# A change to a kernel

A Trainium2 kernel in raw Bass. Each change is traced through the code before it is run; then its result is given, and at the end why.

## The inputs

From the reference program:

~~~python
D_MODEL = 2048
BATCH = 1
SEQ = 256
DEPTH = 1
D_MIX = D_MODEL
CONV_WIDTH = D_MIX // 4
CONV_GROUPS = 4
CONV_GROUP_DIM = CONV_WIDTH // CONV_GROUPS
CONV_K = 3
ATTN_HEAD_DIM = 64
ATTN_HEADS = (D_MIX // 4) // ATTN_HEAD_DIM
ATTN_KV_HEADS = 2
ATTN_WIDTH = ATTN_HEADS * ATTN_HEAD_DIM
ATTN_KV_WIDTH = ATTN_KV_HEADS * ATTN_HEAD_DIM
WINDOW = 128
ATTN_BLOCK = 128
GDN_HEAD_DIM = 128
GDN_WIDTH = D_MIX - CONV_WIDTH - ATTN_WIDTH
GDN_HEADS = GDN_WIDTH // GDN_HEAD_DIM
GDN_CONV_K = 4
GDN_CHUNK = 64
D_FF = 4 * D_MODEL
EPS = 1e-6
IN_SPLITS = (CONV_WIDTH, CONV_WIDTH, CONV_WIDTH,
             ATTN_WIDTH, ATTN_KV_WIDTH, ATTN_KV_WIDTH,
             GDN_WIDTH, GDN_WIDTH, GDN_WIDTH, GDN_WIDTH,
             GDN_HEADS, GDN_HEADS)
D_IN = sum(IN_SPLITS)
kernel_name = "hybrid_parallel_heads_conv_swa_gdn"
_drawn_inputs = setup_inputs
def setup_inputs(seed: int = 0) -> dict:
    key = jax.random.key(seed)
    ks = jax.random.split(key, 18)
    f32 = jnp.float32
    def nrm(k, shape, scale):
        return jax.random.normal(k, shape, f32) * scale
    def gain(k, shape):
        return 1.0 + 0.05 * jax.random.normal(k, shape, f32)
    dt = jnp.exp(jax.random.uniform(ks[12], (DEPTH, GDN_HEADS), f32, math.log(1e-3), math.log(1e-1)))
    return {
        "x": nrm(ks[0], (BATCH, SEQ, D_MODEL), 1.0),
        "norm1_g": gain(ks[1], (DEPTH, D_MODEL)),
        "w_in": nrm(ks[2], (DEPTH, D_MODEL, D_IN), D_MODEL ** -0.5),
        "conv_w": nrm(ks[3], (DEPTH, CONV_K, CONV_WIDTH), CONV_K ** -0.5),
        "conv_out_g": gain(ks[4], (DEPTH, CONV_WIDTH)),
        "q_norm_g": gain(ks[5], (DEPTH, ATTN_HEAD_DIM)),
        "k_norm_g": gain(ks[6], (DEPTH, ATTN_HEAD_DIM)),
        "attn_sinks": nrm(ks[7], (DEPTH, ATTN_HEADS), 1.0),
        "attn_out_g": gain(ks[8], (DEPTH, ATTN_WIDTH)),
        "gdn_conv_w": nrm(ks[9], (DEPTH, GDN_CONV_K, 3 * GDN_WIDTH), GDN_CONV_K ** -0.5),
        "gdn_A_log": jnp.log(jax.random.uniform(ks[10], (DEPTH, GDN_HEADS), f32, 1.0, 16.0)),
        "gdn_dt_bias": dt + jnp.log(-jnp.expm1(-dt)),
        "gdn_norm_g": gain(ks[11], (DEPTH, GDN_HEAD_DIM)),
        "w_out": nrm(ks[13], (DEPTH, D_MIX, D_MODEL), D_MIX ** -0.5),
        "norm2_g": gain(ks[14], (DEPTH, D_MODEL)),
        "w_up": nrm(ks[15], (DEPTH, D_MODEL, D_FF), D_MODEL ** -0.5),
        "w_down": nrm(ks[16], (DEPTH, D_FF, D_MODEL), D_FF ** -0.5),
    }
def setup_inputs(seed=0):
    import zlib
    import numpy as np
    out = dict(_drawn_inputs(seed))
    spreads = {}
    factors = {'conv_out_g': 2.78, 'attn_sinks': 64.0, 'attn_out_g': 2.87, 'gdn_norm_g': 2.981}
    for name, (base, spread) in spreads.items():
        noise = np.random.default_rng([zlib.crc32(name.encode()), seed]).standard_normal(out[name].shape)
        drawn = base * np.exp(spread * noise) if base else spread * noise
        out[name] = __import__('jax').numpy.asarray(drawn.astype(out[name].dtype))
    for name, factor in factors.items():
        out[name] = (out[name] * factor).astype(out[name].dtype)
    return out
~~~

## The kernel

This version passes the check below. Parts that the changes do not touch are left out, as marked.

~~~python
from contextlib import ExitStack
from math import log
import concourse.bass as bass
from concourse import mybir
F32 = mybir.dt.float32
F32R = mybir.dt.float32r
ALU = mybir.AluOpType
ACT = mybir.ActivationFunctionType
AX_X = mybir.AxisListType.X
P = 128
EPS = 1e-6
NEG = -1e30
LOWEST = -3e38
LN_EXP = "natural_log_exp_and_others"
SILU = "silu_and_others"
def build(nc, x, norm1_g, w_in, conv_w, conv_out_g, q_norm_g, k_norm_g, attn_sinks, attn_out_g,
          gdn_conv_w, gdn_A_log, gdn_dt_bias, gdn_norm_g, w_out, norm2_g, w_up, w_down, out):
    S, D = x.shape[1], x.shape[2]
    FF = w_up.shape[2]
    MT = S // P
    KT = D // P
    NB = 512
    CT = NB // P
    KPC = 2
    CPB = KT // KPC
    RING = 4
    AHEAD = 3
    assert S == 256 and D == 2048 and FF % NB == 0 and MT == 2
    CONV_W = D // 4
    HA, DA = attn_sinks.shape[1], q_norm_g.shape[1]
    KV = 2
    HG, DG = gdn_A_log.shape[1], gdn_norm_g.shape[1]
    GDN_W = HG * DG
    assert DG == P and 2 * DA == P and HG == 8 and HA == 8 and CONV_W == NB and HA * DA == NB
    AT_Q = 3 * CONV_W
    AT_K = AT_Q + HA * DA
    KVW = 2 * KV * DA
    GD_Q = AT_K + KVW
    GD_K, GD_V, GD_Z = GD_Q + GDN_W, GD_Q + 2 * GDN_W, GD_Q + 3 * GDN_W
    GD_B = GD_Q + 4 * GDN_W
    BA = 2 * HG
    BLOCKS = [("kv", AT_K), ("aq", AT_Q),
# ... lines 43 to 46 left out
    NBLK = len(BLOCKS)
    AT_KV, AT_AQ, AT_CC, AT_CX, AT_CB, AT_Z = 0, 1, 8, 9, 10, 11
    QUADS = [1, 0, 2, 3]
    CPG = CT // KPC
    NCB = D // NB
    C_OUT = NBLK * CPB
    C_MLP = C_OUT + len(QUADS) * NCB * CPG
    C_LAST_QUAD = C_MLP - NCB * CPG
    FB = FF // NB
    C_LOOP = C_MLP + CPB
    PER = CPB + NCB * CPG
    TURNS = FB - 1
    C_LAST = C_LOOP + PER * TURNS
    CHUNKS = C_LAST + NCB * CPG
    G_MLP = len(QUADS) * NCB
    assert PER % RING == 0 and C_LOOP % RING == 0
    A_KV = CPB + 1
    A_Q = 2 * CPB
    A_HEADS = A_Q + 3
    A_STEPS = 8
    A_NORM = A_HEADS + KV * A_STEPS
    GDN_START = [5 * CPB + 6, 5 * CPB + 6 + 28]
    SILU_AT = [5 * CPB + 2, 8 * CPB + 2]
    LEVELS = 7
    HP = P // 2
    def after(b):
        return CPB * (b + 1)
    with ExitStack() as ctx:
        def sb(name, shape, dt=F32):
            return ctx.enter_context(nc.sbuf_tensor(name, shape, dt))
        def sem(name):
            return ctx.enter_context(nc.semaphore(name))
# ... lines 79 to 84 left out
        mix_hi = sb("mix_hi", [P, KT, S], F32R)
        mix_lo = sb("mix_lo", [P, KT, S], F32R)
        qkv = [[sb(f"gdn_{n}{b}", [P, CT, S]) for n in "kqv"] for b in range(2)]
        tok = sb("tok", [P, MT, NB])
        fm_a = sb("fm_a", [P, CT, S])
# ... lines 90 to 121 left out
        main = ctx.enter_context(nc.psum_tensor("main", [P, 2, MT, NB], F32))
        side = ctx.enter_context(nc.psum_tensor("side", [P, 4, NB], F32))
        N1, N2, CW, CO, AO, GN, QG, KG = KT + 23, 0, KT, KT + 12, KT + 16, KT + 20, KT + 21, KT + 22
        NROWS_B = KG + 1
        GC_TILES = 3 * GDN_W // P
        raw_loaded = [sem(f"raw_loaded{i}") for i in range(RING)]
        hi_ready, lo_ready, chunk_done = sem("hi_ready"), sem("lo_ready"), sem("chunk_done")
# ... lines 129 to 136 left out
        h_turned, h_hi_ready, h_lo_ready = (sem(n) for n in ("h_turned", "h_hi_ready", "h_lo_ready"))
# ... lines 138 to 149 left out
        z_silu, z_prod = sem("z_silu"), sem("z_prod")
# ... lines 151 to 161 left out
        hid_relu, hid_turned, hid_sq, hid_hi, hid_lo = (sem(n) for n in (
            "hid_relu", "hid_turned", "hid_sq", "hid_hi", "hid_lo"))
# ... lines 164 to 169 left out
        def flat(t):
            return t.rearrange("p a b -> p (a b)")
        def pair_ps(i):
            return main[:, i].rearrange("p m n -> p (m n)")
        def side_ps(i):
            return side[:, 2 * i:2 * i + 2].rearrange("p m n -> p (m n)")
        def tiles(t, n):
            return t.rearrange("p (a b) -> p a b", a=n)
        def over(t, n):
            return t.unsqueeze(1).to_broadcast([P, n, t.shape[1]])
        def along(t, w):
            return t.unsqueeze(2).to_broadcast([P, t.shape[1], w])
        att_k = buf[1][:, 0:NB]
        vals = tiles(buf[1][:, NB:NB + MT * KV * DA], MT)
        p1 = tiles(buf[2][:], 4)
        p0 = tiles(half[0][:], 4)
        def turn_ps(which, j):
            if which == 0:
                return (side_ps(0), pair_ps(1), side_ps(1), side_ps(0))[j]
            return side_ps(1)
        def block_ps(b):
            return side_ps(0) if b == NBLK - 1 else pair_ps(b % 2)
        def tap(b, k, t):
            first = {"gq": 0, "gk": HG, "gv": 2 * HG}[BLOCKS[b][0]]
            return k * GC_TILES + first + CT * ((b - 2) // 3) + t
        def raw_value(c):
            return 16 * (c // RING + 1) + 16 * min(c // RING + 1, CPB // RING)
        block = ctx.enter_context(nc.Block())
        @block.sync
        def _(sp):
            def load(c, slot, src):
                if c is not None:
                    sp.wait_ge(lo_ready, c)
                sp.dma_start(raw[:, slot], src).then_inc(raw_loaded[slot], 16)
            for c in range(C_OUT):
                b, k = c // CPB, c % CPB
                kind, col = BLOCKS[b]
                rows = slice(KPC * k, KPC * (k + 1))
                if c < NCB:
                    sp.dma_start(x_sb[:, :, c * NB:(c + 1) * NB],
                                 x_dram[:, :, c * NB:(c + 1) * NB]).then_inc(x_loaded[c], 16)
                free = c - RING + 1 if c >= RING else None
                if kind == "kv":
                    if free is not None:
                        sp.wait_ge(lo_ready, free)
                    sp.dma_start(raw[:, c % RING, :, 0:KVW],
                                 win_v[:, rows, col:col + KVW]).then_inc(raw_loaded[c % RING], 16)
                    sp.dma_start(raw[:, c % RING, :, KVW:KVW + BA],
                                 win_v[:, rows, GD_B:GD_B + BA]).then_inc(raw_loaded[c % RING], 16)
                else:
                    load(free, c % RING, win_v[:, rows, col:col + NB])
# ... lines 221 to 241 left out
            for n in range(NCB):
                sp.wait_ge(group_added, G_MLP + NCB * (FB - 1) + n + 1)
                sp.dma_start(out_dram[:, :, n * NB:(n + 1) * NB],
                             x_sb[:, :, n * NB:(n + 1) * NB]).then_inc(out_stored, 16)
            sp.wait_ge(out_stored, 16 * NCB)
        N_CONST = 16 + 3 * (LEVELS - 1)
        @block.gpsimd
        def _(pool):
            steps = [0]
            def step(ins):
                steps[0] += 1
                ins.then_inc(const_step, 1)
                pool.wait_ge(const_step, steps[0])
            def where(t, base, pattern, mult, fill, op=ALU.is_ge):
                step(pool.affine_select(out=t, in_=t, compare_op=op, fill=fill, base=base,
                                        pattern=pattern, channel_multiplier=mult))
# ... lines 258 to 292 left out
            for b in range(2):
# ... lines 294 to 302 left out
                pool.tensor_tensor(tiles(buf[0][:], units), tiles(buf[0][:], units),
                                   along(flat(gcum[:, h]), P), ALU.subtract).then_inc(gdn_rm2, 1)
                pool.wait_ge(gdn_AT, b + 1)
                pool.tensor_tensor(tiles(buf[1][:], units), tiles(buf[4], units),
                                   over(level[:, 0], units), ALU.mult).then_inc(gdn_tmp, 1)
                pool.wait_ge(gdn_tmp, b + 1)
                pool.tensor_tensor(tiles(buf[7], units), over(ident[:], units),
                                   tiles(buf[1][:], units), ALU.subtract).then_inc(gdn_MT0, 1)
                for l in range(1, LEVELS - 1):
                    if l == 1:
# ... lines 313 to 320 left out
        def _(act):
            def hi(loaded, slot, n=NB, used=None):
                act.wait_ge(raw_loaded[slot], loaded)
                if used is not None:
                    act.wait_ge(chunk_done, used)
                act.activation(w_hi[:, slot, :, 0:n], raw[:, slot, :, 0:n], ACT.Copy).then_inc(hi_ready, 1)
            def hi_of(c):
                if c < CHUNKS:
                    hi(raw_value(c), c % RING, KVW + BA if c < CPB else NB, c - RING + 1 if c >= RING else None)
            def inverse_root(ps, tmp, scale, waited, value, ln_sem, out_sem, bias=0.0):
                act.wait_ge(waited, value)
                act.activation(tmp, ps, ACT.Ln, scale=scale, bias=eps_col[:, 0:1]).then_inc(ln_sem, 1)
                act.wait_ge(ln_sem, value)
                act.activation(tmp, tmp, ACT.Exp, scale=-0.5, bias=bias).then_inc(out_sem, 1)
            def square(which, n):
                q = which * NCB + n
                if which == 0:
                    act.wait_ge(x_loaded[n], 16)
                else:
                    act.wait_ge(group_added, G_MLP - NCB + n + 1)
                if q > 0:
                    act.wait_ge(ss_act, q)
                act.activation(fm_a[:, 0:2].rearrange("p a b -> p (a b)"), x_sb[:, 0, n * NB:(n + 1) * NB],
                               ACT.Square, accum_out=ss[:, 0, n:n + 1]).then_inc(ss_act, 1)
            def scale_of_tokens(which):
                act.wait_ge(ssum_ready, which + 1)
                act.activation(rstd[:], ssum[:], ACT.Ln, scale=1.0 / D, bias=eps_col[:, 0:1]).then_inc(rstd_ln, 1)
                act.wait_ge(rstd_ln, which + 1)
                act.activation(rstd[:], rstd[:], ACT.Exp, scale=-0.5).then_inc(rstd_ready, 1)
            def piece(which, j):
                act.wait_ge(h_turned, which * NCB + j + 1)
                ps = turn_ps(which, j)
                for t in range(CT):
                    k = CT * j + t
                    g = (N2 if which else N1) + k
                    last = act.activation(h_hi[:, k], ps[:, t * S:(t + 1) * S], ACT.Copy, scale=cols_b[:, g:g + 1])
                last.then_inc(h_hi_ready, 1)
            def mixed(order, first, src, gain, waited, value):
                act.wait_ge(waited, value)
                if gain is None:
                    act.activation(mix_hi[:, first:first + CT], src[:], ACT.Copy).then_inc(mix_hi_ready, 1)
                    return
                for t in range(CT):
                    last = act.activation(mix_hi[:, first + t], src[:, t], ACT.Copy,
                                          scale=cols_b[:, gain + t:gain + t + 1])
                last.then_inc(mix_hi_ready, 1)
            def copy_block(b):
                act.wait_ge(chunk_done, after(b))
                if b == 0:
                    act.wait_ge(rstd_ready, 1)
                for m in range(MT):
                    ps, scale = main[:, b % 2, m], rstd[:, m:m + 1]
                    if b == AT_KV:
                        keys = ps[:, 0:KV * DA].rearrange("p (k d) -> p k d", d=DA)
# ... lines 375 to 377 left out
                        act.activation(vals[:, m], ps[:, KV * DA:KVW], ACT.Copy, scale=scale)
                        last = act.activation(ba[:, m], ps[:, KVW:KVW + BA], ACT.Copy, scale=scale)
                    else:
                        last = act.activation(tok[:, m], ps, ACT.Copy, scale=scale)
                last.then_inc(blk_copied, 1)
            def side_work(c):
                for b in range(NBLK):
                    if c == after(b):
                        copy_block(b)
                for n in range(NCB):
                    if c == C_LAST_QUAD + CPG * n + CPG - 1:
                        square(1, n)
                    if c == C_LAST_QUAD + CPG * n + CPG + 2:
                        piece(1, n)
                if c == C_MLP + 3:
                    scale_of_tokens(1)
                if c == A_KV + 1:
                    act.wait_ge(blk_turned, 1)
                    act.activation(buf[4][:, 0:NB], pair_ps(0)[:, 0:NB], ACT.Square).then_inc(att_sq, 1)
                if c == A_KV + 2:
                    inverse_root(side[:, 0], buf[4][:, 0:NB], 1.0 / DA, att_sum, 1, att_ln, att_rs)
                if c == A_KV + 3:
                    act.wait_ge(gate_dve, 3)
                    act.activation(sc[3][:], sc[0][:], ACT.Exp)
                    act.activation(sc[4][:], sc[2][:], ACT.Exp)
# ... lines 403 to 460 left out
                if c == after(AT_CC) + 1:
                    act.wait_ge(blk_turned, AT_CC + 1)
                    act.activation(flat(fm_a[:]), pair_ps(AT_CC % 2), ACT.Copy).then_inc(cm_a, 1)
                if c == after(AT_CX) + 2:
                    act.wait_ge(cm_prod, 1)
# ... lines 466 to 480 left out
                for i in range(2):
                    b = AT_Z + i
                    if c == after(b) + 1:
                        act.wait_ge(blk_turned, b + 1)
                        if i == 1:
                            act.wait_ge(mix_lo_ready, 3)
                        act.activation(flat(fm_a[:]), block_ps(b), ACT.Silu).then_inc(z_silu, 1)
                    if c == after(b) - (3, 2)[i]:
                        act.preload_act_table_set(SILU)
# ... lines 490 to 493 left out
                if c == GDN_START[1] + 26:
                    act.wait_ge(gdn_o1ps, 2)
                    act.wait_ge(gdn_r1, 2)
                    act.dma_start(x_sb[:], x_dram).then_inc(x_back, 16)
            def gdn(i, s):
                k_t, q_t, v_t = qkv[i]
                if s == 0:
                    act.wait_ge(silu_done, 3 * (i + 1))
                    if i:
                        act.wait_ge(gdn_on, i)
                    act.activation(buf[2][:], flat(k_t[:]), ACT.Square).then_inc(gdn_sq, 1)
                    act.activation(buf[3][:], flat(q_t[:]), ACT.Square).then_inc(gdn_sq, 1)
                if s == 1:
                    inverse_root(side_ps(0), buf[2][:], 1.0, gdn_sum, 2 * i + 1, gdn_ln, gdn_rs)
                if s == 2:
                    inverse_root(side_ps(1), buf[3][:], 1.0, gdn_sum, 2 * i + 2, gdn_ln, gdn_rs, bias=q_scale[:, 0:1])
                if s == 3:
                    act.wait_ge(gdn_grow, i + 1)
                    act.activation(tiles(half[0][:], CT),
                                   side_ps(0).rearrange("p (h m t) -> p h m t", h=CT, m=MT)[:, :, 1],
                                   ACT.Exp).then_inc(gdn_eg, 1)
                if s == 5:
                    act.wait_ge(gdn_rm2, i + 1)
                    act.activation(buf[0][:], buf[0][:], ACT.Exp).then_inc(gdn_dec, 1)
                if s == 9:
                    act.wait_ge(gdn_Mps, i + 1)
                    act.wait_ge(gdn_kbe, 2 * i + 2)
                    act.activation(buf[3][:], side_ps(0), ACT.Copy).then_inc(gdn_M0, 1)
                for l in range(1, LEVELS):
                    if s == 8 + 2 * l:
                        if l > 1:
                            act.wait_ge(gdn_MTps, 5 * i + l - 1)
                            act.activation(buf[7], side_ps(1), ACT.Copy).then_inc(gdn_MT, 1)
                        act.wait_ge(gdn_Y, 6 * i + l)
                        if l < LEVELS - 1:
                            act.activation(buf[2][:], side_ps(0), ACT.Copy).then_inc(gdn_Ysb, 1)
                        else:
                            act.activation(buf[2][HP:P, 0:NB], side[HP:P, 0], ACT.Copy).then_inc(gdn_Ysb, 1)
                if s == 22:
                    act.wait_ge(gdn_v0ps, i + 1)
                    act.activation(half[4][:], side[:, 0], ACT.Copy).then_inc(gdn_v0, 1)
                if s == 25:
                    act.wait_ge(gdn_v1ps, i + 1)
                    act.activation(half[4][:], side[:, 0], ACT.Copy).then_inc(gdn_v1, 1)
                if s == 26:
                    act.wait_ge(gdn_o1ps, i + 1)
                    act.activation(q_t[:, :, P:S], tiles(side[:, 1], CT), ACT.Copy).then_inc(gdn_o1, 1)
                    act.wait_ge(gdn_o1, i + 1)
                    act.wait_ge(gdn_o0, i + 1)
                    act.activation(buf[2][:], flat(q_t[:]), ACT.Square).then_inc(gdn_osq, 1)
                if s == 27:
                    inverse_root(side_ps(1), buf[2][:], 1.0 / DG, gdn_osum, i + 1, gdn_oln, gdn_ors)
            act.dma_start(rows_n, norm1_g.rearrange("o (t n) -> (o t) n", n=P)).then_inc(norm1_loaded, 16)
            act.preload_act_table_set(LN_EXP)
            hi_of(0)
            act.wait_ge(cols_ready, 1)
            for j in range(NCB):
                piece(0, j)
                if 0 < j < AHEAD:
                    hi_of(j)
            act.wait_ge(const_step, 3)
            for c in range(C_LOOP):
                hi_of(c + AHEAD)
                if c < NCB:
                    square(0, c)
                if c == NCB + 1:
                    scale_of_tokens(0)
                side_work(c)
            def relu(value):
                act.wait_ge(chunk_done, value)
                for m in range(MT):
                    last = act.activation(tok[:, m], side[:, m], ACT.Relu, scale=rstd[:, m:m + 1])
                last.then_inc(hid_relu, 1)
            def square_hidden(value):
                act.wait_ge(hid_turned, value)
                act.activation(flat(fm_a[:]), side_ps(1), ACT.Square).then_inc(hid_sq, 1)
            def hidden_hi(value):
                act.wait_ge(hid_sq, value)
                act.activation(mix_hi[:, 0:CT], fm_a[:], ACT.Copy).then_inc(hid_hi, 1)
            relu(C_LOOP)
            square_hidden(1)
            with act.Fori(0, TURNS) as it:
                for s in range(PER):
                    c = C_LOOP + s + AHEAD
                    hi(it * (16 * PER // RING) + raw_value(c), c % RING, NB, it * PER + (c - RING + 1))
                    if s == 0:
                        hidden_hi(it + 1)
                    if s == CPB:
                        relu(it * PER + (C_LOOP + CPB))
                    if s == CPB + 4:
                        act.wait_ge(hid_lo, it + 1)
                        square_hidden(it + 2)
            act.wait_ge(chunk_done, C_LAST)
            act.wait_ge(hid_sq, FB)
            for j in range(2):
                act.activation(mix_hi[:, KPC * j:KPC * (j + 1)], fm_a[:, KPC * j:KPC * (j + 1)],
                               ACT.Copy).then_inc(hid_hi, 1)
            for c in range(C_LAST, CHUNKS):
                hi_of(c + AHEAD)
        @block.vector
        def _(dve):
            def lo(ready, slot, n=NB):
                dve.wait_ge(hi_ready, ready)
                dve.tensor_tensor(w_lo[:, slot, :, 0:n], raw[:, slot, :, 0:n],
                                  w_hi[:, slot, :, 0:n].bitcast(F32), ALU.subtract).then_inc(lo_ready, 1)
            def lo_of(c):
                if c < CHUNKS:
                    lo(c + 1, c % RING, KVW + BA if c < CPB else NB)
            def square(which, n):
                q = which * NCB + n
                if which == 0:
                    dve.wait_ge(x_loaded[n], 16)
                else:
                    dve.wait_ge(group_added, G_MLP - NCB + n + 1)
                if q > 0:
                    dve.wait_ge(ss_dve, q)
                cols = x_sb[:, 1, n * NB:(n + 1) * NB]
                dve.tensor_tensor_reduce(fm_a[:, 2:4].rearrange("p a b -> p (a b)"), cols, cols, 1.0, 0.0,
                                         ALU.mult, ALU.add, ss[:, 1, n:n + 1]).then_inc(ss_dve, 1)
            def sum_of_squares(which):
                dve.wait_ge(ss_act, NCB * (which + 1))
                dve.wait_ge(ss_dve, NCB * (which + 1))
                dve.tensor_reduce(ssum[:], ss[:], AX_X, ALU.add).then_inc(ssum_ready, 1)
            def piece(which, j):
                dve.wait_ge(h_hi_ready, which * NCB + j + 1)
                ps = turn_ps(which, j)
                for t in range(CT):
                    k = CT * j + t
                    g = (N2 if which else N1) + k
                    last = dve.scalar_tensor_tensor(h_lo[:, k], ps[:, t * S:(t + 1) * S], cols_b[:, g:g + 1],
                                                    h_hi[:, k].bitcast(F32), ALU.mult, ALU.subtract)
                last.then_inc(h_lo_ready, 1)
            def mixed(order, first, src, gain):
                dve.wait_ge(mix_hi_ready, order + 1)
                if gain is None:
                    dve.tensor_tensor(mix_lo[:, first:first + CT], src[:],
                                      mix_hi[:, first:first + CT].bitcast(F32), ALU.subtract).then_inc(mix_lo_ready, 1)
                    return
                for t in range(CT):
                    last = dve.scalar_tensor_tensor(mix_lo[:, first + t], src[:, t], cols_b[:, gain + t:gain + t + 1],
                                                    mix_hi[:, first + t].bitcast(F32), ALU.mult, ALU.subtract)
                last.then_inc(mix_lo_ready, 1)
            def add_group(done, pair, n):
                dve.wait_ge(chunk_done, done)
                cols = x_sb[:, :, n * NB:(n + 1) * NB]
                dve.tensor_tensor(cols, main[:, pair], cols, ALU.add).then_inc(group_added, 1)
            def add_group_of(c):
                g = (c - C_OUT) // CPG
                add_group(c + 1, (g + 1) % 2, g % NCB)
            gates = [0]
            def gate_op(ins):
                gates[0] += 1
                ins.then_inc(gate_dve, 1)
                dve.wait_ge(gate_dve, gates[0])
            def side_work(c):
                if C_OUT <= c < C_MLP and c % CPG == CPG - 1:
                    if c == C_OUT + CPG - 1:
                        dve.wait_ge(x_back, 16)
                    add_group_of(c)
                for n in range(NCB):
                    if c == C_LAST_QUAD + CPG * n + CPG - 1:
                        square(1, n)
                    if c == C_LAST_QUAD + CPG * n + CPG + 2:
                        piece(1, n)
                if c == C_MLP + 2:
                    sum_of_squares(1)
                if c == 3:
                    dve.wait_ge(cols_turned, 3)
                    dve.tensor_copy(cols_b[:, 0:NROWS_B], side[:, 3, 0:NROWS_B]).then_inc(cols_ready, 1)
                    dve.tensor_copy(cols_a[:], side[:, 3, P:P + 96]).then_inc(cols_ready, 1)
                if c == A_KV + 2:
                    dve.wait_ge(att_rs, 1)
                    dve.scalar_tensor_tensor(att_k, pair_ps(0)[:, 0:NB], cols_b[:, KG:KG + 1], buf[4][:, 0:NB],
                                             ALU.mult, ALU.mult).then_inc(att_qk, 1)
                    dve.wait_ge(att_qk, 1)
# ... lines 669 to 731 left out
                        dve.reciprocal(rden[:], dsum[:]).then_inc(att_den, 1)
                        dve.wait_ge(att_den, 2 * kv + 2)
                        dve.tensor_tensor(p1, p1, along(rden[:, 0:4], S), ALU.mult)
                        dve.tensor_tensor(p0, p0, along(rden[:, 4:8], P), ALU.mult).then_inc(att_p, 1)
                    if c == a + 6:
                        dve.wait_ge(att_pT, kv + 1)
                        dve.tensor_copy(half[1][:], side[:, 2]).then_inc(att_pT0, 1)
                if c == A_NORM + 1:
                    dve.wait_ge(att_rs, 3)
                    dve.tensor_tensor(flat(fm_b[:]), flat(fm_b[:]), buf[4], ALU.mult).then_inc(att_on, 1)
                if c == A_NORM + 2:
                    mixed(0, CT, fm_b, AO)
                for b in range(2, 8):
                    j = c - after(b)
                    if 1 <= j <= 3:
                        if j == 1:
                            dve.wait_ge(conv_first, b - 1)
                        else:
                            dve.wait_ge(conv_step, 3 * (b - 2) + j - 1)
                        dst = qkv[(b - 2) // 3][(b - 2) % 3]
                        for t in range(CT):
                            w = tap(b, 3 - j, t)
                            last = dve.scalar_tensor_tensor(dst[:, t, j:S], pair_ps(b % 2)[:, t * S:(t + 1) * S - j],
                                                            cols_a[:, w:w + 1], dst[:, t, j:S], ALU.mult, ALU.add)
                        last.then_inc(conv_step, 1)
                        if j == 3:
                            dve.wait_ge(conv_step, 3 * (b - 1))
                            dve.engine_nop().then_inc(pair_free, 1)
                for i in range(2):
                    gdn(i, c - GDN_START[i])
                if c == after(AT_CX) + 1:
                    dve.wait_ge(blk_turned, AT_CX + 1)
                    dve.wait_ge(cm_a, 1)
                    dve.tensor_tensor(flat(fm_a[:]), pair_ps(AT_CX % 2), flat(fm_a[:]), ALU.mult).then_inc(cm_prod, 1)
                    dve.wait_ge(cm_prod, 1)
                    dve.engine_nop().then_inc(pair_free, 1)
                for j in (1, 2):
                    if c == after(AT_CX) + 1 + j:
                        if j == 1:
                            dve.wait_ge(cm_first, 1)
                        else:
                            dve.wait_ge(cm_step, 1)
                        for t in range(CT):
                            w = CW + (2 - j) * CT + t
                            last = dve.scalar_tensor_tensor(fm_b[:, t, j:S], fm_a[:, t, 0:S - j], cols_b[:, w:w + 1],
                                                            fm_b[:, t, j:S], ALU.mult, ALU.add)
                        last.then_inc(cm_step, 1)
                if c == after(AT_CC) + 1:
                    dve.wait_ge(cm_a, 1)
                    dve.engine_nop().then_inc(pair_free, 1)
                if c == after(AT_CB) + 1:
                    dve.wait_ge(blk_turned, AT_CB + 1)
                    dve.wait_ge(cm_step, 2)
                    dve.tensor_tensor(flat(fm_b[:]), pair_ps(AT_CB % 2), flat(fm_b[:]), ALU.mult).then_inc(cm_out, 1)
                if c == after(AT_CB) + 4:
                    dve.wait_ge(cm_rs, 1)
                    dve.engine_nop().then_inc(pair_free, 1)
                    dve.tensor_tensor(flat(fm_b[:]), flat(fm_b[:]), flat(tok[:]), ALU.mult).then_inc(cm_on, 1)
                if c == after(AT_CB) + 5:
                    mixed(1, 0, fm_b, CO)
                for i in range(2):
                    b = AT_Z + i
                    if b == NBLK - 1 and c == after(b) + 1:
                        dve.wait_ge(blk_copied, NBLK)
                        dve.engine_nop().then_inc(pair_free, 1)
                    if c == after(b) + 2:
                        dve.wait_ge(z_silu, i + 1)
                        if b < NBLK - 1:
                            dve.engine_nop().then_inc(pair_free, 1)
                        dve.wait_ge(gdn_on, i + 1)
                        dve.tensor_tensor(flat(fm_a[:]), flat(fm_a[:]), flat(qkv[i][1][:]), ALU.mult).then_inc(z_prod, 1)
                    if c == after(b) + 3:
                        mixed(2 + i, 2 * CT + CT * i, fm_a, None)
            def gdn(i, s):
                k_t, q_t, v_t = qkv[i]
                units = 2 * CT
                h = slice(4 * i, 4 * i + 4)
                if s == 2:
                    dve.wait_ge(gdn_rs, 2 * i + 1)
                    dve.tensor_tensor(flat(k_t[:]), flat(k_t[:]), buf[2][:], ALU.mult).then_inc(gdn_kn, 1)
                if s == 3:
# ... lines 813 to 815 left out
                    if i == 0:
                        dve.wait_ge(att_scores, KV)
                    else:
                        dve.wait_ge(gdn_Y, 6 * i)
                    dve.tensor_tensor(tiles(buf[0][:], units), tiles(side_ps(0), units), over(upper_add[:], units),
# ... lines 821 to 848 left out
                for l in range(1, LEVELS):
                    if s == 9 + 2 * l:
                        dve.wait_ge(gdn_upd, 6 * i + l)
                        if l < LEVELS - 1:
                            if l == 1:
                                dve.wait_ge(gdn_M0, i + 1)
                            dve.tensor_tensor(buf[3][:], buf[3][:], side_ps(1), ALU.subtract).then_inc(gdn_M, 1)
                        else:
                            dve.tensor_scalar(tiles(buf[7], units)[0:HP, :, HP:P], tiles(side[:, 2], units)[0:HP],
                                              -1.0, None, ALU.mult).then_inc(gdn_MTlast, 1)
# ... lines 859 to 862 left out
                if s == 24:
                    dve.wait_ge(gdn_kSps, i + 1)
                    vb = buf[6].rearrange("p (h m t) -> p h m t", h=CT, m=MT)[:, :, 1]
                    dve.tensor_tensor(tiles(half[0][:], CT), vb, tiles(side[:, 3], CT), ALU.subtract).then_inc(gdn_r1, 1)
                if s == 27:
                    dve.wait_ge(gdn_ors, i + 1)
                    dve.scalar_tensor_tensor(flat(q_t[:]), flat(q_t[:]), cols_b[:, GN:GN + 1], buf[2][:],
                                             ALU.mult, ALU.mult).then_inc(gdn_on, 1)
            dve.wait_ge(cols_turned, 1)
            dve.tensor_copy(cols_b[:, N1:N1 + KT], main[:, 0, 0, 0:KT]).then_inc(cols_ready, 1)
            lo_of(0)
            for j in range(NCB):
                piece(0, j)
                if 0 < j < AHEAD:
                    lo_of(j)
            for c in range(C_LOOP):
                lo_of(c + AHEAD)
                if c < NCB:
                    square(0, c)
                if c == NCB:
                    sum_of_squares(0)
                side_work(c)
            def hidden_lo(value):
                dve.wait_ge(hid_hi, value)
                dve.tensor_tensor(mix_lo[:, 0:CT], fm_a[:], mix_hi[:, 0:CT].bitcast(F32),
                                  ALU.subtract).then_inc(hid_lo, 1)
            with dve.Fori(0, TURNS) as it:
                for s in range(PER):
                    lo(it * PER + (C_LOOP + s + AHEAD + 1), (s + AHEAD) % RING)
                    if s == 0:
                        hidden_lo(it + 1)
                    if s >= CPB and (s - CPB) % CPG == CPG - 1:
                        n = (s - CPB) // CPG
                        add_group(it * PER + (C_LOOP + s + 1), (G_MLP + n + 1) % 2, n)
            for j in range(2):
                half_tiles = slice(KPC * j, KPC * (j + 1))
                dve.wait_ge(hid_hi, FB + j)
                dve.tensor_tensor(mix_lo[:, half_tiles], fm_a[:, half_tiles],
                                  mix_hi[:, half_tiles].bitcast(F32), ALU.subtract).then_inc(hid_lo, 1)
            for c in range(C_LAST, CHUNKS):
                lo_of(c + AHEAD)
                if (c - C_LAST) % CPG == CPG - 1:
                    n = (c - C_LAST) // CPG
                    add_group(c + 1, (G_MLP + n + 1) % 2, n)
        @block.tensor
        def _(pe):
            def chunk(ready, slot, lhs, k, banks, n, first, last):
                hi_t, lo_t = lhs
                pe.wait_ge(lo_ready, ready)
                for j in range(KPC):
                    for m in range(MT):
                        a_hi = hi_t[:, k + j, m * P:(m + 1) * P]
                        a_lo = lo_t[:, k + j, m * P:(m + 1) * P]
                        w_h, w_l = w_hi[:, slot, j, 0:n], w_lo[:, slot, j, 0:n]
                        o = banks[:, m, 0:n]
                        end = last and j == KPC - 1
                        pe.matmul(o, a_hi, w_h, start=first and j == 0, stop=False)
                        pe.matmul(o, a_hi, w_l, start=False, stop=False)
                        ins = pe.matmul(o, a_lo, w_h, start=False, stop=end)
                ins.then_inc(chunk_done, 1)
            h_t, mix_t = (h_hi, h_lo), (mix_hi, mix_lo)
            def turn_piece(which, j):
                if which == 0:
                    pe.wait_ge(x_loaded[j], 16)
                    if j == 3:
                        pe.wait_ge(h_lo_ready, 1)
                else:
                    pe.wait_ge(group_added, G_MLP - NCB + j + 1)
                    if j > 0:
                        pe.wait_ge(h_lo_ready, NCB + j)
                ps = turn_ps(which, j)
                for t in range(CT):
                    for m in range(MT):
                        ins = pe.transpose(ps[:, t * S + m * P:t * S + (m + 1) * P],
                                           x_sb[:, m, (CT * j + t) * P:(CT * j + t + 1) * P], ident[:])
                ins.then_inc(h_turned, 1)
            def turn_block(b):
                pe.wait_ge(blk_copied, b + 1)
                if b == NBLK - 1:
                    pe.wait_ge(gdn_o1, 2)
                ps = block_ps(b)
                if b == AT_KV:
                    for k in range(KV):
                        for m in range(MT):
                            ins = pe.transpose(ps[:, k * S + m * P:k * S + (m + 1) * P],
                                               tok[:, m, k * P:(k + 1) * P], ident[:])
                else:
                    for t in range(CT):
                        for m in range(MT):
                            ins = pe.transpose(ps[:, t * S + m * P:t * S + (m + 1) * P],
                                               tok[:, m, t * P:(t + 1) * P], ident[:])
                ins.then_inc(blk_turned, 1)
            def sums(ps, weights, src, n=2):
                for j in range(n):
                    ins = pe.matmul(ps[:, j * NB:(j + 1) * NB], weights[:], src[:, j * NB:(j + 1) * NB],
                                    start=True, stop=True)
                return ins
            def side_work(c):
                for b in range(NBLK):
                    if c == (A_KV if b == AT_KV else after(b)):
                        turn_block(b)
                for n in range(NCB):
                    if c == C_LAST_QUAD + CPG * n + CPG + 1:
                        turn_piece(1, n)
                if c == 2:
                    pe.wait_ge(h_lo_ready, 3)
                    pe.wait_ge(rows_loaded, 16 * 9)
                    pe.transpose(side[:, 3, 0:NROWS_B], rows_b[0:NROWS_B, :],
                                 ident[0:NROWS_B, 0:NROWS_B]).then_inc(cols_turned, 1)
                    pe.wait_ge(convw_loaded, 16)
                    pe.transpose(side[:, 3, P:P + 96], rows_a, ident[0:96, 0:96]).then_inc(cols_turned, 1)
                if c == A_KV + 1:
                    pe.wait_ge(att_sq, 1)
                    pe.wait_ge(const_step, N_CONST)
                    sums(side[:, 0], pair_ones, buf[4], 1).then_inc(att_sum, 1)
# ... lines 978 to 1029 left out
                if c == after(AT_CB) + 2:
                    pe.wait_ge(cm_sq, 1)
                    sums(pair_ps(AT_CB % 2), ones, flat(tok[:])).then_inc(cm_sum, 1)
            def gdn(i, s):
                k_t, q_t, v_t = qkv[i]
                units = [(h, m) for h in range(CT) for m in range(MT)]
                def unit(t, h, m):
                    return t[:, (2 * h + m) * P:(2 * h + m + 1) * P]
                def head(t, h):
                    return t[:, h * P:(h + 1) * P]
                def column(t, h, m):
                    return t[:, 4 * i + h, m:m + 1].to_broadcast([P, P])
# ... lines 1042 to 1158 left out
            pe.wait_ge(norm1_loaded, 16)
            pe.transpose(main[:, 0, 0, 0:KT], rows_n, ident[0:KT, 0:KT]).then_inc(cols_turned, 1)
            for j in range(NCB):
                turn_piece(0, j)
            pe.wait_ge(cols_ready, 1)
            for c in range(C_OUT):
# ... lines 1165 to 1167 left out
                if b == 0:
                    pe.wait_ge(h_lo_ready, k * KPC // CT + 1)
                n = KVW + BA if b == AT_KV else NB
                chunk(c + 1, c % RING, h_t, k * KPC, main[:, b % 2], n, k == 0, k == CPB - 1)
                side_work(c)
            for c in range(C_OUT, C_MLP):
                g, k = (c - C_OUT) // CPG, (c - C_OUT) % CPG
                if k == 0:
                    if g < 2:
                        pe.wait_ge(pair_free, NBLK - 1 + g)
                    else:
                        pe.wait_ge(group_added, g - 1)
                    if g % NCB == 0:
                        pe.wait_ge(mix_lo_ready, g // NCB + 1)
                chunk(c + 1, c % RING, mix_t, QUADS[g // NCB] * CT + k * KPC, main[:, (g + 1) % 2], NB,
                      k == 0, k == CPG - 1)
                side_work(c)
            def turn_hidden(value):
                pe.wait_ge(hid_relu, value)
                for t in range(CT):
                    for m in range(MT):
                        ins = pe.transpose(side_ps(1)[:, t * S + m * P:t * S + (m + 1) * P],
                                           tok[:, m, t * P:(t + 1) * P], ident[:])
                ins.then_inc(hid_turned, 1)
            for k in range(CPB):
                pe.wait_ge(h_lo_ready, NCB + k * KPC // CT + 1)
                chunk(C_MLP + k + 1, (C_MLP + k) % RING, h_t, k * KPC, side[:, 0:2], NB, k == 0, k == CPB - 1)
                side_work(C_MLP + k)
            turn_hidden(1)
            with pe.Fori(0, TURNS) as it:
                pe.wait_ge(hid_relu, it + 1)
                for s in range(CPB):
                    chunk(it * PER + (C_LOOP + s + 1), s % RING, h_t, s * KPC, side[:, 0:2], NB,
                          s == 0, s == CPB - 1)
                pe.wait_ge(hid_lo, it + 1)
                for s in range(CPB, PER):
                    n, k = (s - CPB) // CPG, (s - CPB) % CPG
                    if k == 0:
                        pe.wait_ge(group_added, it * NCB + (G_MLP + n - 1))
                    chunk(it * PER + (C_LOOP + s + 1), s % RING, mix_t, k * KPC, main[:, (G_MLP + n + 1) % 2], NB,
                          k == 0, k == CPG - 1)
                    if s == CPB + 2:
                        turn_hidden(it + 2)
            for c in range(C_LAST, CHUNKS):
                n, k = (c - C_LAST) // CPG, (c - C_LAST) % CPG
                if n == 0:
                    pe.wait_ge(hid_lo, FB + k)
                if k == 0:
                    pe.wait_ge(group_added, G_MLP + NCB * (FB - 1) + n - 1)
                chunk(c + 1, c % RING, mix_t, k * KPC, main[:, (G_MLP + n + 1) % 2], NB, k == 0, k == CPG - 1)
_INS = ["x", "norm1_g", "w_in", "conv_w", "conv_out_g", "q_norm_g", "k_norm_g", "attn_sinks", "attn_out_g",
        "gdn_conv_w", "gdn_A_log", "gdn_dt_bias", "gdn_norm_g", "w_out", "norm2_g", "w_up", "w_down"]
def kernel(**inputs):
    import numpy as np
    import concourse.bacc as bacc
    from concourse.bass_utils import run_bass_kernel_spmd
    nc = bacc.Bacc("TRN2", target_bir_lowering=False, num_devices=1)
    arrays, args = {}, []
    for name in _INS:
        a = np.ascontiguousarray(inputs[name])
        arrays[f"in_{name}"] = a
        args.append(nc.dram_tensor(f"in_{name}", a.shape, mybir.dt.from_np(a.dtype), kind="ExternalInput").ap())
    args.append(nc.dram_tensor("out_0", inputs["x"].shape, F32, kind="ExternalOutput").ap())
    build(nc, *args)
    r = run_bass_kernel_spmd(nc, [arrays], core_ids=[0])
    return r.results[0]["out_0"]
~~~

## The check

Each version is built for the chip and then run in the instruction-level simulator with its race detector on. The run must end, and the outputs must be finite and agree with the reference within bounds. A version can fail by a data race, a semaphore race, a deadlock, NaN or inf, wrong values, a read of memory that it has not written, or a refusal by the build. The simulator fills memory that was never written with NaN and refuses most reads of bytes that still belong to an earlier tile. The race detector takes semaphore waits and drains, with what follows from them, as order. Queue order serves between TensorE's matmuls and transposes, except in the row-tile case below; on another engine it does not order a compute instruction's write after an earlier compute instruction's read, whatever the distance. It also counts as data races, when nothing orders them, two engines on one PSUM bank and 32-partition quadrant, reads included; two matmuls from different row tiles of one tiling mode into one bank and quadrant; and two Pool instructions in which different Q7 cores both read or both write the same 16 partitions, the cores being counted from each operand's start partition. A wait on an engine's compute instruction covers its earlier compute instructions. Most reads of SBUF or PSUM bytes last written under another tensor's name are refused, padding included.

## Change 1, to the kernel above

~~~diff
--- before.py
+++ after.py
@@ -186,7 +186,9 @@
         def turn_ps(which, j):
             if which == 0:
                 return (side_ps(0), pair_ps(1), side_ps(1), side_ps(0))[j]
-            return side_ps(1)
+            return (side_ps(1), side_ps(0), side_ps(1), side_ps(1))[j]
+        def turn_slot(n):
+            return C_LAST_QUAD + CPG * n + CPG + (1 if n < NCB - 1 else 2)
         def block_ps(b):
             return side_ps(0) if b == NBLK - 1 else pair_ps(b % 2)
         def tap(b, k, t):
@@ -387,7 +389,7 @@
                 for n in range(NCB):
                     if c == C_LAST_QUAD + CPG * n + CPG - 1:
                         square(1, n)
-                    if c == C_LAST_QUAD + CPG * n + CPG + 2:
+                    if c == turn_slot(n) + 1:
                         piece(1, n)
                 if c == C_MLP + 3:
                     scale_of_tokens(1)
@@ -553,12 +555,15 @@
                     hi_of(j)
             act.wait_ge(const_step, 3)
             for c in range(C_LOOP):
-                hi_of(c + AHEAD)
+                if c < CPB or c >= C_OUT:
+                    hi_of(c + AHEAD)
                 if c < NCB:
                     square(0, c)
                 if c == NCB + 1:
                     scale_of_tokens(0)
                 side_work(c)
+                if CPB <= c < C_OUT:
+                    hi_of(c + AHEAD)
             def relu(value):
                 act.wait_ge(chunk_done, value)
                 for m in range(MT):
@@ -583,10 +588,9 @@
                     if s == CPB + 4:
                         act.wait_ge(hid_lo, it + 1)
                         square_hidden(it + 2)
-            act.wait_ge(chunk_done, C_LAST)
             act.wait_ge(hid_sq, FB)
             for j in range(2):
-                act.activation(mix_hi[:, KPC * j:KPC * (j + 1)], fm_a[:, KPC * j:KPC * (j + 1)],
+                act.activation(mix_hi[:, CT + KPC * j:CT + KPC * (j + 1)], fm_a[:, KPC * j:KPC * (j + 1)],
                                ACT.Copy).then_inc(hid_hi, 1)
             for c in range(C_LAST, CHUNKS):
                 hi_of(c + AHEAD)
@@ -653,7 +657,7 @@
                 for n in range(NCB):
                     if c == C_LAST_QUAD + CPG * n + CPG - 1:
                         square(1, n)
-                    if c == C_LAST_QUAD + CPG * n + CPG + 2:
+                    if c == turn_slot(n) + 1:
                         piece(1, n)
                 if c == C_MLP + 2:
                     sum_of_squares(1)
@@ -741,6 +745,8 @@
                     dve.tensor_tensor(flat(fm_b[:]), flat(fm_b[:]), buf[4], ALU.mult).then_inc(att_on, 1)
                 if c == A_NORM + 2:
                     mixed(0, CT, fm_b, AO)
+                for i in range(2):
+                    gdn(i, c - GDN_START[i])
                 for b in range(2, 8):
                     j = c - after(b)
                     if 1 <= j <= 3:
@@ -757,8 +763,6 @@
                         if j == 3:
                             dve.wait_ge(conv_step, 3 * (b - 1))
                             dve.engine_nop().then_inc(pair_free, 1)
-                for i in range(2):
-                    gdn(i, c - GDN_START[i])
                 if c == after(AT_CX) + 1:
                     dve.wait_ge(blk_turned, AT_CX + 1)
                     dve.wait_ge(cm_a, 1)
@@ -791,7 +795,7 @@
                     mixed(1, 0, fm_b, CO)
                 for i in range(2):
                     b = AT_Z + i
-                    if b == NBLK - 1 and c == after(b) + 1:
+                    if b == NBLK - 1 and c == after(b):
                         dve.wait_ge(blk_copied, NBLK)
                         dve.engine_nop().then_inc(pair_free, 1)
                     if c == after(b) + 2:
@@ -876,12 +880,15 @@
                 if 0 < j < AHEAD:
                     lo_of(j)
             for c in range(C_LOOP):
-                lo_of(c + AHEAD)
+                if c < CPB or c >= C_OUT:
+                    lo_of(c + AHEAD)
                 if c < NCB:
                     square(0, c)
                 if c == NCB:
                     sum_of_squares(0)
                 side_work(c)
+                if CPB <= c < C_OUT:
+                    lo_of(c + AHEAD)
             def hidden_lo(value):
                 dve.wait_ge(hid_hi, value)
                 dve.tensor_tensor(mix_lo[:, 0:CT], fm_a[:], mix_hi[:, 0:CT].bitcast(F32),
@@ -895,10 +902,10 @@
                         n = (s - CPB) // CPG
                         add_group(it * PER + (C_LOOP + s + 1), (G_MLP + n + 1) % 2, n)
             for j in range(2):
-                half_tiles = slice(KPC * j, KPC * (j + 1))
+                last_tiles = slice(CT + KPC * j, CT + KPC * (j + 1))
                 dve.wait_ge(hid_hi, FB + j)
-                dve.tensor_tensor(mix_lo[:, half_tiles], fm_a[:, half_tiles],
-                                  mix_hi[:, half_tiles].bitcast(F32), ALU.subtract).then_inc(hid_lo, 1)
+                dve.tensor_tensor(mix_lo[:, last_tiles], fm_a[:, KPC * j:KPC * (j + 1)],
+                                  mix_hi[:, last_tiles].bitcast(F32), ALU.subtract).then_inc(hid_lo, 1)
             for c in range(C_LAST, CHUNKS):
                 lo_of(c + AHEAD)
                 if (c - C_LAST) % CPG == CPG - 1:
@@ -928,8 +935,8 @@
                         pe.wait_ge(h_lo_ready, 1)
                 else:
                     pe.wait_ge(group_added, G_MLP - NCB + j + 1)
-                    if j > 0:
-                        pe.wait_ge(h_lo_ready, NCB + j)
+                    if j > 1:
+                        pe.wait_ge(h_lo_ready, NCB + j - (j == 2))
                 ps = turn_ps(which, j)
                 for t in range(CT):
                     for m in range(MT):
@@ -962,7 +969,7 @@
                     if c == (A_KV if b == AT_KV else after(b)):
                         turn_block(b)
                 for n in range(NCB):
-                    if c == C_LAST_QUAD + CPG * n + CPG + 1:
+                    if c == turn_slot(n):
                         turn_piece(1, n)
                 if c == 2:
                     pe.wait_ge(h_lo_ready, 3)
@@ -1214,7 +1221,7 @@
                     pe.wait_ge(hid_lo, FB + k)
                 if k == 0:
                     pe.wait_ge(group_added, G_MLP + NCB * (FB - 1) + n - 1)
-                chunk(c + 1, c % RING, mix_t, k * KPC, main[:, (G_MLP + n + 1) % 2], NB, k == 0, k == CPG - 1)
+                chunk(c + 1, c % RING, mix_t, CT + k * KPC, main[:, (G_MLP + n + 1) % 2], NB, k == 0, k == CPG - 1)
 _INS = ["x", "norm1_g", "w_in", "conv_w", "conv_out_g", "q_norm_g", "k_norm_g", "attn_sinks", "attn_out_g",
         "gdn_conv_w", "gdn_A_log", "gdn_dt_bias", "gdn_norm_g", "w_out", "norm2_g", "w_up", "w_down"]
 def kernel(**inputs):
~~~

### Trace

1. The hunks, in order.
- `turn_ps(1, j)` becomes `side_ps(1), side_ps(0), side_ps(1), side_ps(1)`; new `turn_slot(n)`. PSUM `side` banks 0-1 come into use for piece 1.
- ACT `piece(1, n)` moves to `turn_slot(n) + 1`.
- ACT `hi_of(c + AHEAD)` goes after `side_work(c)` for `CPB <= c < C_OUT`.
- ACT tail: `chunk_done, C_LAST` wait removed; `mix_hi` tiles shift by `CT`.
- DVE `piece(1, n)` to `turn_slot(n) + 1`; `gdn` moves ahead of the conv taps; the last block's `pair_free` nop goes from `after(b) + 1` to `after(b)`.
- DVE `lo_of` is moved in the same way as `hi_of`; the final `mix_lo` tiles shift by `CT`.
- PE `turn_piece(1, j)`: `h_lo_ready` wait now only for `j > 1`, with value `NCB + j - (j == 2)`; its slot is `turn_slot(n)`.
- PE last chunks read `mix_t` at `CT + k * KPC`.

2. Constants. KT = 16, CPB = 8, CPG = 2, NCB = 4. The highest printed block index is `AT_Z` = 11, with two z blocks, so NBLK = 13. C_OUT = 104, C_MLP = 136, C_LAST_QUAD = 128, C_LOOP = 144, PER = 16, FB = 16, TURNS = 15, C_LAST = 384, CHUNKS = 392, G_MLP = 16. `turn_slot` gives 131, 133, 135, 138; pieces on ACT and DVE fall at c = 132, 134, 136, 139.

3. Does `turn_piece(1, 1)` at c = 133 overwrite something live in `side_ps(0)`? The last printed user is block 12: `block_ps(12)` is `side_ps(0)`, turned at c = 104, read by ACT Silu at 105, which increments `z_silu` to 2. DVE waits on that, makes `z_prod`, and ACT and DVE `mixed` bring `mix_lo_ready` to 4. PE waits for 4 at g = 12, c = 128. The write at 133 is ordered after that read.

4. Pieces 0, 2 and 3 share `side_ps(1)`. `turn_piece(1, 2)` waits `h_lo_ready` ≥ 4 + 2 - 1 = 5. The four pieces of `which == 0` give 4, so 5 is DVE's piece(1, 0), which itself follows ACT's via `h_hi_ready`. `turn_piece(1, 3)` waits 7, meaning piece(1, 2). Those two reuses close.

5. Who next writes `side_ps(0)` after piece 1? The MLP chunks: `chunk(C_MLP + k + 1, ..., h_t, k * KPC, side[:, 0:2], NB, k == 0, ...)`. `side[:, 0:2]` is the same two banks as `side_ps(0)`. Chunk c = 136, k = 0, has `start=True` and writes both banks fully. Piece 1 is read from there by ACT (`h_hi[:, k]` from `ps[:, t * S:...]`) and by DVE (`h_lo`), both issued at c = 134. What orders chunk 136 after those reads?

6. Waits on PE from the turn at 133 to chunk 136:
- chunk 134: `group_added` ≥ 14 (g = 15), `lo_ready` ≥ 135.
- chunk 135: `lo_ready` ≥ 136; then `turn_piece(1, 2)`: `group_added` ≥ 16 - 4 + 3 = 15 and `h_lo_ready` ≥ 5.
- chunk 136: `h_lo_ready` ≥ 4 + 0 + 1 = 5, then `lo_ready` ≥ 137.

DVE's piece(1, 1) raises `h_lo_ready` to 6, so 5 does not cover it.

7. Can `group_added` or `lo_ready` cover it indirectly? `group_added` 15 comes from g = 14, added at DVE c = 104 + 29 = 133, before the piece at 134. `lo_ready` 137 is `lo_of(136)`, issued at DVE c = 133, where c ≥ C_OUT keeps `lo_of` before `side_work`. It waits `hi_ready` 137, from ACT's `hi_of(136)` at c = 133, also before ACT's piece at 134. No increment that PE has waited for follows either reader.

The first PE wait that reaches piece(1, 1) is chunk 138, k = 2: `h_lo_ready` ≥ 4 + 4 // 4 + 1 = 6. Chunks 136 and 137 have by then written the banks. PE's left-out side-work lines could hold a wait in principle, but the printed ones around 978 to 1029 sit between the A_KV steps and `after(AT_CB) + 2` = 90, and nothing printed at c = 133 to 135 supplies one.

8. Is this a race even if timing usually separates the accesses? Two chunks and eight transposes of PE work lie between, which may let the readers finish, but no semaphore makes it so. The Trainium skill's page "PSUM — Partial Sum Buffer" says that a TensorE write and a ScalarE or VectorE read on one bank and quadrant at once collide, without arbitration by the hardware. Here the write also overwrites the bytes being read. In the earlier layout piece 1 lay in banks 2-3, apart from the MLP chunks.

9. Does the moved `hi_of`/`lo_of` stop the queues earlier? At c = 8, `side_work(8)` runs with chunks through 10 prepared. `copy_block(b)` at c = after(b) waits `chunk_done` = c, i.e. chunk c - 1, already prepared. At 103 chunk 106 is prepared after side work; at 104, chunk 107 before it. Sequence is unbroken, so `raw_value`, slots and `lo_ready` counts stay. Printed waits on PE work at c or c + 1 need chunks at most c + 1. Parts of `gdn` and `side_work` are left out and are not judged.

10. `gdn` ahead of conv taps: printed overlap uses distinct buffers, with `pair_free` increments still in block order. The nop at c = 104 waits `blk_copied` 13, which ACT's `copy_block(12)` gives at c = 104 after `hi_of(107)`, needing `chunk_done` ≥ 104, which PE reaches with chunk 103. PE's g = 0 waits `pair_free` 12, g = 1 waits 13. No cycle.

11. Tail: does dropping `chunk_done, C_LAST` expose `mix_hi[:, 4:8]`? Those tiles are read by chunks 104-111 (QUADS[0] = 1). ACT's last loop `hi` waits `chunk_done` ≥ 14·16 + 159 = 383, well past them. The loop chunks read tiles 0-3. DVE writes `mix_lo` tiles 4-7 after `hid_hi` 16 and 17, inheriting that order. `hid_lo` becomes 16, 17, which PE waits as FB + k; PE reads `CT + k * KPC` = 4 and 6, the tiles written. This part holds.

12. Finding: chunk 136 on PE writes PSUM `side` banks 0-1 unordered with the ACT and DVE reads of piece(1, 1). The missing edge is independent of schedule, and no earlier printed failure was found. The forecast is that the race detector reports a data race there; wrong values would only be a later possibility on an unlucky timing.

Verdict before the run: it fails with a data race (chance of passing: 4 in 100).

### Result

The version failed with a data race.

~~~text
PsumBankConflict: PSUM bank conflict (core 0): PE WRITE(side) and the earlier Activation READ(side) both use PSUM bank 4, partitions 0-31, and nothing orders them: the earlier instruction is Activation instruction #341 and engine PE is only synchronized with Activation instructions through #337.
Prior Instruction I-1402 : ACT Activation out=[dt.float32r@h_hi_set+1280:[[4096, 128], [1, 256]]] in=[dt.float32@side_set+256:[[2048, 128], [1, 256]], 0, dt.float32@cols_b_set+5:[[56, 128], [1, 1]], 0] func=ActivationFunctionType.Copy 
Current Instruction I-5033 :  PE Matmult wait:S[lo_ready]>=137 out=[dt.float32@side_set:[[2048, 128], [1, 512]]] in=[dt.float32r@w_hi_set:[[4096, 128], [1, 512]], dt.float32r@h_hi_set:[[4096, 128], [1, 128]]] start_tensor_calc=True stop_tensor_calc=False tile_size=(128, 128) tile_position=(0, 0) 
~~~

## Trying a fix

Steps 5 to 7 found it: `lo_ready` ≥ 137 marks chunk 136, writing `side`; Activation #341, `h_hi_set+1280` (tile 5), is piece(1, 1); PE knows Activation only through #337. The first MLP chunk needs `h_lo_ready` ≥ 6, covering both readers and keeping the new layout.

~~~diff
--- before.py
+++ after.py
@@ -1198,5 +1198,5 @@
                 ins.then_inc(hid_turned, 1)
             for k in range(CPB):
-                pe.wait_ge(h_lo_ready, NCB + k * KPC // CT + 1)
+                pe.wait_ge(h_lo_ready, NCB + max(k * KPC // CT + 1, 2))
                 chunk(C_MLP + k + 1, (C_MLP + k) % RING, h_t, k * KPC, side[:, 0:2], NB, k == 0, k == CPB - 1)
                 side_work(C_MLP + k)
~~~

The sixth `h_lo_ready` increment follows DVE's reads of piece(1, 1) and, through `h_hi_ready`, ACT's, so chunk 136 follows both. That piece needs only the turn at 133 and chunks before 136, so no cycle appears. Chunks from 138 on keep their values, and a seventh increment arriving early is ordered after the six counted. The remaining risk is the tail, which this run never reached; by the trace it holds. Chance of passing: 92 in 100.

The patched version passed the check.

The run confirms the raised wait, with no further fault in the simulator; it was not run on a chip. The patch cures the fault. Chunk 136 gives up its overlap with the reads of piece(1, 1); the same wait repeated at chunk 137 adds nothing. The tail, which the failing run had not reached, now passes as part of the whole, with no run of its own.

## Why change 1 failed

The rule is that a PSUM bank and 32-partition quadrant may be written again only when its last readers on the other engines are ordered before the write, by a wait or by what follows from one. A count that an earlier tile on the same semaphore supplies does not show that a later one was read.

In the passing kernel 5 was enough, because all four pieces lay in `side_ps(1)`, apart from `side[:, 0:2]`.

The rule is the checker's; the Trainium skill's PSUM page says that hardware does not arbitrate such accesses, so a chip is exposed too.

The trace in hindsight. The forecast was right and by the real cause. Steps 5 to 7 decided it, and they hold. Step 7 allowed for a wait in left-out PE lines; the message shows that no such wait covers the read. Steps 9 and 10 rest partly on unprinted `gdn` lines; the pass of the patched version, which keeps those moves, supports them in the simulator. The same pass supports step 11 on the tail, with its last loop wait of 224 + 159 = 383.

To carry over. When a PSUM tile moves to other banks, find the next writer of those banks and check that its waits, directly or through what follows from them, cover the last reads of the moved tile on every other engine, not merely those of an earlier tile on the same semaphore.
